# A change to a kernel

A Trainium2 kernel in raw Bass. Each change is traced through the code before it is run; then its result is given, and at the end why.

## The inputs

From the reference program:

~~~python
D_MODEL = 2048
BATCH = 1
SEQ = 256
DEPTH = 1
N_Q_HEADS = 16
N_KV_HEADS = 4
Q_GROUP = N_Q_HEADS // N_KV_HEADS
HEAD_DIM = 128
WINDOW = 128
BLOCK = 128
ATTN_WIDTH = N_Q_HEADS * HEAD_DIM
KV_WIDTH = N_KV_HEADS * HEAD_DIM
SSM_WIDTH = D_MODEL // 2
SSM_GROUP = 16
SSM_GROUPS = SSM_WIDTH // SSM_GROUP
SSM_STATE = 64
DT_MIN = 1e-3
DT_MAX = 1e-1
PEER_HEADS = 8
N_KEYS = 128
N_EXPERTS = N_KEYS * N_KEYS
PEER_QDIM = 256
PEER_HALF = PEER_QDIM // 2
PEER_TOPK = 16
PEER_TOKEN_BLOCK = 128
RMS_EPS = 1e-6
IN_WIDTH = ATTN_WIDTH + 2 * KV_WIDTH + SSM_WIDTH + 2 * D_MODEL
IN_SPLITS = (ATTN_WIDTH, ATTN_WIDTH + KV_WIDTH, ATTN_WIDTH + 2 * KV_WIDTH,
             ATTN_WIDTH + 2 * KV_WIDTH + SSM_WIDTH,
             ATTN_WIDTH + 2 * KV_WIDTH + SSM_WIDTH + D_MODEL)
MIX_WIDTH = D_MODEL
ATTN_WIDTH_2 = MIX_WIDTH // 2
REC_WIDTH = MIX_WIDTH - ATTN_WIDTH_2
N_ATTN_HEADS = 8
V_HEAD_DIM = ATTN_WIDTH_2 // N_ATTN_HEADS
QK_NOPE_DIM = 128
QK_ROPE_DIM = 64
Q_BLOCK = 128
def setup_inputs(seed=0):
    out = dict(first_inputs(seed))
    for name, value in second_inputs(seed + 1).items():
        if name != "x":
            out[name + "_2"] = value
    return out
def setup_inputs(seed=0):
    import zlib
    import numpy as np
    out = dict(_drawn_inputs(seed))
    spreads = {}
    factors = {'mix_norm_g': 3.569,
     'q_norm_g': 6.414,
     'k_norm_g': 6.442,
     'attn_sink': 3.943,
     'ssm_a_re': 64.0,
     'q_norm_g_2': 2.703,
     'k_head_norm_g_2': 2.68,
     'b_rgate_2': 6.192,
     'b_igate_2': 2.901,
     'ffn_norm_g_2': 7.547,
     'ssm_b_re': 2.902,
     'ssm_b_im': 2.893,
     'ssm_c_re': 2.805,
     'ssm_c_im': 2.923,
     'ffn_norm_g': 4.398,
     'conv_b_2': 3.257,
     'attn_out_norm_g_2': 2.903,
     'rec_out_norm_g_2': 2.909}
    for name, (base, spread) in spreads.items():
        noise = np.random.default_rng([zlib.crc32(name.encode()), seed]).standard_normal(out[name].shape)
        drawn = base * np.exp(spread * noise) if base else spread * noise
        out[name] = __import__('jax').numpy.asarray(drawn.astype(out[name].dtype))
    for name, factor in factors.items():
        out[name] = (out[name] * factor).astype(out[name].dtype)
    return out
~~~

## The kernel

This version passes the check below. Parts that the changes do not touch are left out, as marked.

~~~python
from contextlib import ExitStack
import numpy as np
import concourse.bass as bass
from concourse import mybir
F32 = mybir.dt.float32
I32 = mybir.dt.int32
U32 = mybir.dt.uint32
ALU = mybir.AluOpType
ACT = mybir.ActivationFunctionType
AX = mybir.AxisListType.X
ds = bass.ds
P = 128
T = 256
NT = T // P
D = 2048
KD = D // P
SLOTS = 8
SLOT = 2048
KS = 4
EPS = 1e-6
# ... lines 21 to 28 left out
NKEY, TOPK, PH = 128, 16, 8
# ... lines 30 to 34 left out
DENSE = 32
SKIP = 32768
Q_LORA, KV_LORA, ROPE, NH2 = 512, 256, 64, 8
NOPE = 128
QKD = NOPE + ROPE
W_C = Q_LORA + KV_LORA + ROPE
# ... lines 41 to 46 left out
R_U, R_QKV, R_GATE, R_GLU, R_AO, R_WO, R_PQ = 0, 1, 4, 8, 10, 12, 14
R_IN2, R_MID, R_WO2, R_PQ2 = 16, 19, 20, 22
B_U, B_QKV, B_GLU, B_AO, B_WO, B_PQ = 0, 1, 8, 12, 14, 16
B_IN2, B_UQ, B_WO2, B_PQ2 = 20, 23, 27, 31
# ... lines 51 to 54 left out
def uses(b, r):
    return r + MORE_USES[b] if isinstance(r, int) and r >= R_IN2 else r
# ... lines 57 to 61 left out
        self.eng, self.sem, self.n = eng, sem, 0
# ... lines 63 to 66 left out
    def wait(self, upto=None):
# ... lines 68 to 70 left out
    def link(self, ins):
        self.add(ins)
        self.wait()
# ... lines 74 to 83 left out
def turned_at(n):
    u, g = divmod(n, GRP)
    return 2 * u + g // 8 if u and g % 8 == 7 and 2 * u + g // 8 < UNITS else None
GATE_T = 8
# ... lines 88 to 97 stand in the diff
        def sb(name, cols, dt=F32):
            return ctx.enter_context(nc.sbuf_tensor(name, [P, cols], dt))
        def sem(name):
            return ctx.enter_context(nc.semaphore(name))
        wring = sb("wring", SLOTS * SLOT)
        big = sb("big", SLOTS * SLOT)
        xs = sb("xs", NT * D)
# ... lines 105 to 111 stand in the diff
        h = hs[:, :].rearrange("p (t c) -> p t c", t=NT)
        hT = ht[:, :].rearrange("p (k n) -> p k n", k=KD)
# ... lines 114 to 117 left out
        ident = cn[:, 0:128]
# ... lines 119 to 126 left out
        stat = cn[:, 602:634]
        iota16 = cn[:, 128:144]
        ones_c = cn[:, 636:637]
        par = cn[:, 640:752]
        tok_mod = cn[:, 752:760]
# ... lines 132 to 149 stand in the diff
        tb_evac = sem("tb_evac")
# ... lines 151 to 191 left out
        x_ready = sem("x_ready")
# ... lines 193 to 213 left out
        acc_used = sem("row_sums_used")
# ... lines 215 to 219 left out
        du_evac = sem("dense_up_evacuated")
# ... lines 221 to 230 left out
        par_loaded = sem("par_loaded")
# ... lines 232 to 238 stand in the diff
        c_rms = sem("latent_rms")
# ... lines 240 to 244 left out
        lru_act = sem("lru_activated")
# ... lines 246 to 255 stand in the diff
        s2_done = sem("scores2_done")
# ... lines 257 to 268 left out
        gain = sc[:, 0:D]
# ... lines 270 to 298 left out
        NB = 3
# ... lines 300 to 374 left out
        msq2, rms2, rs2 = sm2[:, 0:34], sm2[:, 34:66], sm2[:, 66:98]
# ... lines 376 to 389 left out
        def _(sp):
            def fill(b, src, r):
                if not (isinstance(r, int) and r == 0):
                    sp.wait_ge(wused[b], uses(b, r))
                n = src.shape[1] * src.shape[2]
                dst = wslot[:, b, 0:n].rearrange("p (k n) -> p k n", k=src.shape[1])
                sp.dma_start(dst, src).then_inc(wfull[b], 16)
            def fill_round(w, r, col):
                for b in range(SLOTS):
# ... lines 399 to 405 stand in the diff
            with sp.Fori(0, 4) as i:
                fill_round(w_in, i + R_GATE, i * 1024 + 4096)
            with sp.Fori(0, 2) as i:
                for b in range(SLOTS):
# ... lines 410 to 472 left out
        def _(pool):
# ... lines 474 to 527 left out
            def fetch(layer, m, table, index):
                slot_free(layer, m)
                pool.indirect_dma_start(
                    out=gslot[:, m % RING, :], out_offset=None, in_=table[0],
# ... lines 532 to 538 stand in the diff
                                  allow_small_or_imprecise_dtypes=True))
                st.link(pool.affine_select(out=below, in_=below, compare_op=ALU.is_gt, fill=0.0, base=0,
                                           pattern=[[-1, P]], channel_multiplier=1))
                pool.sem_inc(pop_const, 1)
# ... lines 543 to 558 left out
            pool.wait_ge(x_ready, 16)
            for i in range(ROPE // 2):
# ... lines 561 to 573 stand in the diff
        def _(pe):
            def dense_slot(b, r, lhs, used, kt=KD, w_cols=512):
                g, per = b // 4, kt // KS
                if b % per == 0 and used is not None:
                    pe.wait_ge(pair_evac[g if per == 4 else (b // 2) % 2], used)
                pair = g if per == 4 else (b // 2) % 2
                pe.wait_ge(wfull[b], uses(b, r) * 16 + 16)
                for kk in range(KS):
                    k = (b % per) * KS + kk
                    for t in range(NT):
                        mm = pe.matmul(dense_bank[2 * pair + t][:, 0:w_cols], lhs[:, k, t * P:(t + 1) * P],
                                       wslot[:, b, kk * w_cols:(kk + 1) * w_cols], start=(k == 0),
                                       stop=(k == kt - 1))
                mm.then_inc(wused[b], 1)
            def dense_slot_T(b, r, rhs, used):
# ... lines 589 to 592 left out
                for kk in range(KS):
                    k = (b % 4) * KS + kk
                    for c in range(4):
                        mm = pe.matmul(dense_bank[2 * g + c // 2][:, (c % 2) * T:(c % 2 + 1) * T],
# ... lines 597 to 599 left out
            batches = [0]
            def transpose_tiles(src, ready, level):
                for t in range(NT):
                    pe.wait_ge(ready, level + t + 1)
                    for kk in range(4):
                        n = batches[0]
                        if n >= 2:
                            pe.wait_ge(tb_evac, n - 1)
                        for j in range(4):
                            c = (kk * 4 + j) * P
# ... lines 610 to 624 stand in the diff
            tr.then_inc(sp_t, 1)
            def b_times_u(k, m):
                pe.wait_ge(bu_used, k * 8 + 2 * m + 2)
                for part in range(2):
                    for s in (2 * m, 2 * m + 1):
                        q, d = q_and_d(s)
                        rows = slice(32 * q, 32 * q + 32)
                        mm = pe.matmul(mb[s % 2][:, part * T:(part + 1) * T], b_t[rows, d, part, :],
# ... lines 633 to 739 left out
            with pe.Fori(0, 2) as i:
                for b in range(SLOTS):
# ... lines 742 to 753 stand in the diff
                tr.then_inc(keys_t, 1)
            def key_scores(layer, b_pq, i):
                pe.wait_ge(pair_evac[i % 4 // 2], 2 * b_pq + 2 * (i // 4) + i % 2 + 1)
# ... lines 757 to 759 left out
                for t in range(NT):
                    mm = pe.matmul(mb[i % 2][:, t * P:(t + 1) * P], pqT[:, i % 3, t * P:(t + 1) * P],
                                   keyT[i // PH][:, i % PH, :], start=True, stop=True)
                mm.then_inc(sk_done, 1)
            def sum_squares(layer, part):
                pe.wait_ge(pop_dve, 5 * layer + part + 1)
                for t in range(NT):
                    for hd in range(4 * part, 4 * part + 4):
                        mm = pe.matmul(tb[0][:, 0:P], ones_m, squares[:, t, hd, :], start=(part == t == hd == 0),
# ... lines 769 to 771 left out
            def turn_sums(layer):
                pe.wait_ge(pop_dve, 5 * layer + 3)
                pe.transpose(tb[1][:, 0:P], pop, ident).then_inc(pop_pe, 1)
            def list_product(layer):
                pe.wait_ge(pop_dve, 5 * layer + 4)
                pe.matmul(tb[1][:, P:P + DENSE], ones_m, sub(rHT), start=True, stop=True).then_inc(pop_pe, 1)
            def turn_early(n):
                pe.wait_ge(spread_ready, n + 1)
                pe.matmul(tb[0][:, 256:256 + GRP], sub(rCA)[:, 0:P], tok_div, start=True, stop=True).then_inc(turned, 1)
            def query_chunk(layer, r_pq, b_pq, i):
                b, r = query_slot(i, r_pq)
# ... lines 783 to 798 stand in the diff
                        pe.wait_ge(pop_const, layer + 1)
                        sum_squares(layer, 0)
                    elif (i, part) == (8, 2):
                        sum_squares(layer, 1)
                    elif (i, part) == (9, 1):
                        turn_sums(layer)
                    elif (i, part) == (9, 3):
                        list_product(layer)
# ... lines 807 to 814 stand in the diff
                pe.wait_ge(sk_evac, CHUNKS * (layer + 1))
            def down_quarter(layer, i):
                r, part = divmod(i, 4)
                bank = dense_out[r // 2 % 2]
                if part == 0:
                    pe.wait_ge(sdn_full[r % 2], 16 * (layer * (DENSE // 2) + r // 2 + 1))
                    if r % 2 == 0 and r >= 4:
                        pe.wait_ge(dd_evac, layer * (DENSE // 2) + r // 2 - 1)
                for k in range(4 * part, 4 * part + 4):
                    mm = pe.matmul(bank[:, (r % 2) * T:(r % 2 + 1) * T], sdn[:, r % 2, k * P:(k + 1) * P], hT[:, k, :],
# ... lines 825 to 889 left out
            def expert_products(layer):
# ... lines 891 to 894 left out
                for u in range(UNITS + 1):
                    for g in range(GRP):
# ... lines 897 to 909 left out
                        for i in range(quarter_at(n), quarter_at(n + 1)):
# ... lines 911 to 916 stand in the diff
                pe.wait_ge(gates_loaded, 32)
                pe.wait_ge(xc_ready, 1)
                for hh in range(NH2):
                    if hh >= 2:
                        pe.wait_ge(gate_act, 2 * (hh - 1))
                    for g in range(2):
# ... lines 923 to 934 stand in the diff
                if b == 4:
                    lru_gates()
                dense_slot_T(b, R_IN2 + 2, hT, 2 * (B_IN2 + 2))
            pe.wait_ge(c_ready, 1)
            for t in range(NT):
                for n_tr, lo in ((4, 0), (2, 4)):
                    n = batches[0]
                    pe.wait_ge(tb_evac, n - 1)
# ... lines 943 to 974 left out
            with pe.Fori(0, NH2 // 2) as i2:
# ... lines 976 to 998 left out
                for e in range(2):
# ... lines 1000 to 1002 left out
                    for n, (t, key) in enumerate(((0, 0), (1, 0), (1, 1))):
                        mm = pe.matmul(dense_bank[e][:, t * P:(t + 1) * P], head_v[e][:, key, :],
                                       prob2T[e][:, n * P:(n + 1) * P], start=(n == 0), stop=(n != 1),
                                       skip_group_check=True)
                    mm.then_inc(o2_done, 1)
            for b in (6, 7):
# ... lines 1009 to 1026 stand in the diff
                        n = batches[0]
                        act.wait_ge(tb_filled, n + 1)
                        act.activation(hT[:, kk * 4:(kk + 1) * 4, t * P:(t + 1) * P],
# ... lines 1030 to 1042 stand in the diff
            act.dma_start(step2, a["ssm_log_step"].rearrange("l d (g two) -> (l d g) two",
# ... lines 1044 to 1114 left out
            def attention_head(j, g, r, used):
# ... lines 1116 to 1144 left out
                act.wait_ge(glu_used, used)
                for t in range(NT):
                    act.activation(glu_sg[:, t, :], dense_bank[2 + t][:, :], ACT.Sigmoid).then_inc(pair_evac[1], 1)
# ... lines 1148 to 1151 left out
            evac_tiles()
            def peer_soft(u, b):
# ... lines 1154 to 1166 stand in the diff
                                   tb[n % 2][:, :], ACT.Copy).then_inc(keys_evac, 1)
                for i in range(CHUNKS):
                    b, r = query_slot(i, r_pq)
                    act.wait_ge(wused[b], r + 1)
                    if i >= 3:
                        act.wait_ge(sk_done, CHUNKS * layer + i - 2)
                    act.activation(pqT[:, i % 3, :], dense_bank[i % 4][:, 0:T], ACT.Copy).then_inc(
                        pair_evac[i % 4 // 2], 1)
                    act.wait_ge(sk_done, CHUNKS * layer + i + 1)
                    act.activation(score_of[:, :, i % PH, i // PH, :],
                                   mb[i % 2][:, 0:T].rearrange("p (t c) -> p t c", t=NT), ACT.Copy).then_inc(sk_evac, 1)
                    if i in (9, 10):
                        peer_soft(layer * UNITS + i - 9, i - 9)
# ... lines 1180 to 1208 left out
            def peer_units(layer):
                base = layer * UNITS
                for u in range(UNITS):
                    for k in range(TOPK):
# ... lines 1213 to 1218 left out
                            copy_gates(layer, gate_batch_at(n) // 2)
# ... lines 1220 to 1229 stand in the diff
                src = (a[name][0].rearrange("j (k p) -> (j k) p", p=P) if name == "conv_w_2"
                       else a[name][0].rearrange("(k p) -> k p", p=P))
# ... lines 1232 to 1244 stand in the diff
            act.activation(trig, ang, ACT.Sin, scale=TWO_PI_BELOW).then_inc(trig_ready, 1)
# ... lines 1246 to 1248 left out
            act.activation(lp[:, 8:16], lp[:, 0:8], ACT.Exp, scale=-1.0).then_inc(lam_act, 1)
# ... lines 1250 to 1252 left out
            act.wait_ge(c_msq, 1)
# ... lines 1254 to 1292 left out
            def up_evac(b):
                act.wait_ge(wused[b], uses(b, R_MID) + 1)
                dst, col = (q2f, b * 512) if b < 3 else (kv2f, (b - 3) * 512)
                for t in range(NT):
                    act.activation(dst[:, t, col:col + 512], dense_bank[2 * (b % 2) + t][:, :],
                                   ACT.Copy).then_inc(pair_evac[b % 2], 1)
# ... lines 1299 to 1305 left out
            act.wait_ge(pair_evac[1], 2 * B_WO2 - 2)
# ... lines 1307 to 1314 stand in the diff
                for e in range(2):
                    j = i2 * 2 + e
                    act.wait_ge(o2_done, j + 1)
                    hj = ds(j, 1)
# ... lines 1319 to 1329 left out
                for e in range(2):
                    j = i2 * 2 + e
                    act.wait_ge(nm2_ready, j + 3)
                    for t, (lo, hi) in enumerate(tile_keys):
                        act.activation(prob2[e][:, lo:hi], prob2[e][:, lo:hi], ACT.Exp, bias=att[e][0][:, t:t + 1],
                                       accum_out=att[e][1][:, t:t + 1]).then_inc(p2_exp, 1)
                for e in range(2):
                    j = i2 * 2 + e
                    act.wait_ge(pt2_done, j + 1)
# ... lines 1339 to 1345 stand in the diff
            st = Steps(v, dve)
            v.sem_inc(bu_used, 2)
            v.sem_inc(de_ready, 2)
            v.sem_inc(y_evac, 1)
# ... lines 1350 to 1369 stand in the diff
            v.wait_ge(ssm_loaded, 48)
# ... lines 1371 to 1547 left out
            with v.Fori(0, 2) as i:
                for g in range(2):
                    v.wait_ge(wused[4 * g + 3], i + R_AO + 1)
                    for t in range(NT):
                        m = proj[:, t, ds(i * 1024 + (C_GA + g * 512), 512)]
                        v.tensor_tensor(m, dense_bank[2 * g + t][:, :], m, ALU.mult).then_inc(pair_evac[g], 1)
                    v.wait_ge(pair_evac[g], i * 2 + (2 * B_AO + 2))
                    for t in range(NT):
                        m = proj[:, t, ds(i * 1024 + (C_GA + g * 512), 512)]
                        gb = proj[:, t, ds(i * 1024 + (C_GB + g * 512), 512)]
                        st.add(v.tensor_tensor(m, m, gb, ALU.add))
                    st.wait()
# ... lines 1560 to 1576 stand in the diff
                c = 16 * s
# ... lines 1578 to 1717 left out
            def take_gates(layer, b):
                v.wait_ge(gate_done, layer * GRP + b + 1)
                if b == 0:
                    v.wait_ge(dd_evac, (layer + 1) * (DENSE // 2))
                w = dense_w[:, :, b * 16:(b + 1) * 16]
                v.tensor_tensor(w, gate_bank[:, 0:16 * DENSE].rearrange("p (n r) -> p r n", r=DENSE), w,
# ... lines 1724 to 1730 stand in the diff
                rank_keys(layer)
# ... lines 1732 to 1740 left out
                for u in range(UNITS + 1):
                    for k in range(TOPK):
# ... lines 1743 to 1769 left out
                            add_row_sums(layer, 0, 3)
# ... lines 1771 to 1788 stand in the diff
                st.add(v.tensor_scalar(a0[:, t, :], inv_freq, pos_f[:, t:t + 1], None, ALU.mult))
# ... lines 1790 to 1869 left out
            def branch_mean(n):
                v.wait_ge(sums_done, 2 * n + 1)
                v.tensor_scalar(stat[:, 24 + 2 * n:26 + 2 * n], mb[0][:, 0:2], 1.0 / REC, EPS, ALU.mult,
                                ALU.add).then_inc(sums_done, 1)
# ... lines 1874 to 1886 stand in the diff
            branch_mean(0)
            q2f = big[:, 5760:8832]
            rope_k = c2[:, :, Q_LORA + KV_LORA:W_C]
# ... lines 1890 to 1896 left out
            st.add(v.tensor_reduce(msq2[:, 16:32], qk2_sq[:, 0:2048].rearrange("p (r c) -> p r c", c=NOPE), AX,
                                   ALU.add))
# ... lines 1899 to 1906 stand in the diff
            st.link(v.tensor_tensor(q_rows, q_rows, rs2[:, 0:16].unsqueeze(2).broadcast_to([P, 16, QKD]), ALU.mult))
# ... lines 1908 to 1925 left out
            for (p, q_, op, lo) in ((k1, k2, ALU.subtract, 0), (k2, k1, ALU.add, half)):
                st.add(v.tensor_tensor(u0, p, trig[:, 1], ALU.mult))
                st.link(v.tensor_tensor(u1, q_, trig[:, 0], ALU.mult))
                st.link(v.tensor_tensor(krr[:, :, lo:lo + half], u0, u1, op))
            v.tensor_tensor(krh, krr.unsqueeze(2).broadcast_to([P, NT, NH2, ROPE]),
                            rs2[:, 16:32].rearrange("p (t h) -> p t h", t=NT).unsqueeze(3)
# ... lines 1932 to 1938 stand in the diff
            with v.Fori(0, NH2 // 2) as i2:
# ... lines 1940 to 1954 left out
                for e in range(2):
                    j = i2 * 2 + e
                    v.wait_ge(o2_done, j + 3)
                    v.tensor_copy(hT[:, ds(j, 1), :].rearrange("p a n -> p (a n)"),
                                  dense_bank[e][:, 0:T]).then_inc(o2_evac, 1)
# ... lines 1960 to 1962 left out
            branch_to_x(0, 3)
            branch_mean(1)
# ... lines 1965 to 1976 stand in the diff
# ... lines 1977 to 1996 left out
~~~

## The check

Each version is built for the chip and then run in the instruction-level simulator with its race detector on. The run must end, and the outputs must be finite and agree with the reference within bounds. A version can fail by a data race, a semaphore race, a deadlock, NaN or inf, wrong values, a read of memory that it has not written, or a refusal by the build. The simulator fills memory that was never written with NaN and refuses most reads of bytes that still belong to an earlier tile.

## Change 1, to the kernel above

~~~diff
--- before.py
+++ after.py
@@ -88,10 +88,11 @@
 GATE_N = P // GATE_T
 GATE_AT = {101 + 2 * i: i for i in range(GATE_N)} | {136 + 2 * i: GATE_N + i for i in range(GATE_N)}
 FIRST_UP = 169
+NORM_2 = 269
 def gate_batch_at(n):
     return GATE_AT.get(n)
 def up_part_at(n):
-    return min(max(n - FIRST_UP, 0) * 3 // 2, 4 * DENSE)
+    return min(max(n - FIRST_UP, 0) * 4 // 3, 4 * DENSE)
 def two_blocks(nc, a, out):
     ctx = ExitStack()
     with ctx:
@@ -105,7 +106,7 @@
         hs = sb("hs", NT * D)
         ht = sb("ht", KD * T)
         sc = sb("sc", 7168)
-        cn = sb("cn", 912)
+        cn = sb("cn", 976)
         wslot = wring[:, :].rearrange("p (s c) -> p s c", s=SLOTS)
         gslot = big[:, :].rearrange("p (s c) -> p s c", s=SLOTS)
         x = xs[:, :].rearrange("p (t c) -> p t c", t=NT)
@@ -132,18 +133,23 @@
         tok_div = cn[:, 760:776]
         col_mask = cn[:, 776:904].rearrange("p (r c) -> p r c", r=4)
         row_a = cn[:, 904:912]
+        gain_cols = cn[:, 912:976]
+        gain_rows = sc[0:64, 2048:2176]
         psum = [ctx.enter_context(nc.psum_tensor(f"bank{i}", [P, 512], F32)) for i in range(8)]
         dense_bank = psum[0:4]
         tb = psum[4:6]
         mb = psum[6:8]
-        x_loaded = sem("x_loaded")
+        x_loaded = [sem(f"x_loaded{t}") for t in range(NT)]
         small_loaded = sem("small_loaded")
         wfull = [sem(f"wfull{b}") for b in range(SLOTS)]
         wused = [sem(f"wused{b}") for b in range(SLOTS)]
         pair_evac = [sem(f"pair_evac{g}") for g in range(2)]
         consts_ready = sem("consts_ready")
         gain_loaded = sem("gain_loaded")
-        msq_ready = sem("msq_ready")
+        gain_turned = sem("gain_turned")
+        squares_ready = sem("squares_summed")
+        diag_ready = sem("row_scales_ready")
+        tile0_done = sem("first_tile_done")
         rms_ready = sem("rms_ready")
         h_ready = sem("h_ready")
         tb_filled = sem("tb_filled")
@@ -232,7 +238,6 @@
         par_t = sem("par_transposed")
         par_ready = sem("par_ready")
         rope_loaded = sem("rope_loaded")
-        inv_ready = sem("inv_freq_ready")
         ang_ready = sem("angles_ready")
         trig_ready = sem("trig_ready")
         c_msq = sem("latent_msq")
@@ -246,10 +251,7 @@
         lru_dve = sem("lru_elementwise")
         lam_act = sem("lambda_exp")
         lam_dve = sem("lambda_decay")
-        qk2_msq = sem("qk2_msq")
-        qk2_rms = sem("qk2_rms")
         qk2_ready = sem("qk2_ready")
-        causal_ready = sem("causal_ready")
         hd_copied = sem("head_copied")
         hd_t = sem("head_transposed")
         hd_tevac = sem("head_t_evacuated")
@@ -399,7 +401,7 @@
                     k = (b % 4) * KS
                     fill(b, w[:, k:k + KS, ds(col + (b // 4) * 512, 512)], r)
             for t in range(NT):
-                sp.dma_start(x[:, t, :], a["x"][0, t * P:(t + 1) * P, :]).then_inc(x_loaded, 16)
+                sp.dma_start(x[:, t, :], a["x"][0, t * P:(t + 1) * P, :]).then_inc(x_loaded[t], 16)
             fill_round(w_in, R_U, 3072)
             with sp.Fori(0, 3) as i:
                 fill_round(w_in, i + R_QKV, i * 1024)
@@ -532,7 +534,7 @@
                     in_offset=bass.IndirectOffsetOnAxis(ap=index, axis=0),
                     bounds_check=NKEY * NKEY - 1, oob_is_err=False).then_inc(row_full[m % RING], 16)
             def popularity_constants(layer):
-                pool.wait_ge(h_ready, 4 * (layer + 1))
+                pool.wait_ge(h_ready, 2 * (layer + 1))
                 st.add(pool.memset(ones_m, 1.0))
                 st.add(pool.memset(below, 1.0))
                 st.link(pool.iota(chan, pattern=[[0, 1]], base=0, channel_multiplier=1,
@@ -561,13 +563,13 @@
                 st.add(pool.memset(inv_freq[:, i:i + 1], float(
                     np.float32(ROPE_THETA) ** np.float32(-i / np.float32(ROPE // 2)))))
             st.wait()
-            pool.sem_inc(inv_ready, 1)
-            pool.wait_ge(qk2_msq, 1)
+            pool.sem_inc(consts_ready, 1)
+            pool.wait_ge(c_msq, 2)
             st.link(pool.memset(causal, 0.0))
             for lo in (0, 2 * P):
                 st.link(pool.affine_select(out=causal[:, lo:lo + P], in_=causal[:, lo:lo + P], compare_op=ALU.is_ge,
                                            fill=-HUGE, base=0, pattern=[[-1, P]], channel_multiplier=1))
-            pool.sem_inc(causal_ready, 1)
+            pool.sem_inc(consts_ready, 1)
             popularity_constants(1)
             gathers(1, a["peer_u_2"], a["peer_v_2"])
         @block.tensor
@@ -610,15 +612,49 @@
                             tr = pe.transpose(tb[n % 2][:, j * P:(j + 1) * P], src[:, t, c:c + P], ident)
                         tr.then_inc(tb_filled, 1)
                         batches[0] += 1
+            def scaled_tile(m, t, kk):
+                n = batches[0]
+                pe.wait_ge(diag_ready, 2 * m + t + 1)
+                if n >= 2:
+                    pe.wait_ge(tb_evac, n - 1)
+                for j in range(4):
+                    c = (kk * 4 + j) * P
+                    mm = pe.matmul(tb[n % 2][:, j * P:(j + 1) * P], x[:, t, c:c + P], h[:, t, 0:P], start=True,
+                                   stop=True)
+                mm.then_inc(tb_filled, 1)
+                batches[0] += 1
+            def slots_by_tile(bs, r, lhs, used, kt, bank):
+                pe.wait_ge(pair_evac[bank // 2], used)
+                for t in range(NT):
+                    for b in bs:
+                        if t == 0:
+                            pe.wait_ge(wfull[b], uses(b, r) * 16 + 16)
+                        for kk in range(KS):
+                            k = (b - bs[0]) * KS + kk
+                            mm = pe.matmul(dense_bank[bank + t][:, :], lhs[:, k, t * P:(t + 1) * P],
+                                           wslot[:, b, kk * 512:(kk + 1) * 512], start=(k == 0), stop=(k == kt - 1))
+                        if t == 0 and b == bs[-1]:
+                            mm.then_inc(tile0_done, 1)
+                        elif t:
+                            mm.then_inc(wused[b], 1)
+                            yield b - bs[0]
             pe.wait_ge(consts_ready, 1)
+            pe.wait_ge(gain_loaded, 64)
+            pe.transpose(mb[0][:, 0:64], gain_rows, ident[0:64, 0:64]).then_inc(gain_turned, 1)
             pe.sem_inc(bt_done, 1)
             pe.sem_inc(bu_done, 2)
             pe.sem_inc(y_done, 1)
             pe.sem_inc(o_done, 2)
-            transpose_tiles(h, h_ready, 0)
-            pe.wait_ge(tb_evac, 8)
+            for kk in range(4):
+                scaled_tile(0, 0, kk)
+            scaled_tile(0, 1, 0)
+            scaled_tile(0, 1, 1)
             for b in range(SLOTS):
+                if b < 4:
+                    pe.wait_ge(tb_evac, 5 + b)
                 dense_slot_T(b, R_U, hT, None)
+                if b < 2:
+                    scaled_tile(0, 1, b + 2)
             pe.wait_ge(sp_done, 1)
             for j, w in enumerate((6, 7, 8, 9)):
                 tr = pe.transpose(tb[0][:, j * 64:(j + 1) * 64], pw[w], ident[0:64, 0:64])
@@ -742,12 +778,17 @@
                     dense_slot(b, i + R_AO, hT, i * 2 + 2 * B_AO)
             transpose_tiles(proj[:, :, C_GA:C_GA + D], merged_ready, 0)
             pe.wait_ge(tb_evac, 16)
-            with pe.Fori(0, 2) as i:
-                for b in range(SLOTS):
-                    dense_slot(b, i + R_WO, hT, i * 2 + 2 * B_WO)
+            for c in range(4):
+                i, g = divmod(c, 2)
+                for s in slots_by_tile(range(4 * g, 4 * g + 4), R_WO + i, hT, 2 * (B_WO + i), KD, 2 * g):
+                    if c == 3 and s in (1, 2):
+                        scaled_tile(1, 0, 2 * s - 2)
+                        scaled_tile(1, 0, 2 * s - 1)
             def turn_keys(layer, n):
                 if n >= 2:
                     pe.wait_ge(keys_evac, 4 * layer + n - 1)
+                else:
+                    pe.wait_ge(tb_evac, batches[0] - 1 + n)
                 for j in range(4):
                     i = n * 4 + j
                     tr = pe.transpose(tb[n % 2][:, j * P:(j + 1) * P], key_n[:, i % PH, i // PH, :], ident)
@@ -783,16 +824,22 @@
                 pe.wait_ge(pair_evac[i % 4 // 2], 2 * b_pq + (2 * (i // 4) + i % 2 - 1 if i >= 4 else 0))
                 pe.wait_ge(wfull[b], 16 * r + 16)
                 for part in range(4):
+                    if i == 0:
+                        pe.wait_ge(tb_evac, batches[0] - (1, 1, 1, 0)[part])
                     for k in range(4 * part, 4 * part + 4):
                         mm = pe.matmul(dense_bank[i % 4][:, 0:T], wslot[:, b, k * P:(k + 1) * P], hT[:, k, :],
                                        start=(k == 0), stop=(k == KD - 1))
                     if part == 3:
                         mm.then_inc(wused[b], 1)
-                    if i == 0:
-                        if part == 0:
+                    if i == 0 and part < 2:
+                        scaled_tile(2 * layer + 1, 1, part + 2)
+                    elif i == 0:
+                        if part == 2:
                             pe.wait_ge(keys_loaded, 32 * (layer + 1))
-                        turn_keys(layer, part)
-                    elif part == 0:
+                        turn_keys(layer, part - 2)
+                    elif i == 1 and part < 2:
+                        turn_keys(layer, part + 2)
+                    elif part == (2 if i == 1 else 0):
                         key_scores(layer, b_pq, i - 1)
                     elif (i, part) == (6, 1):
                         pe.wait_ge(keys_evac, 4 * layer + 4)
@@ -807,8 +854,8 @@
                     elif i in (11, 13) and part == 2:
                         turn_early(layer * UNITS + i // 2 - 5)
             def peer_scores(layer, r_pq, b_pq):
-                transpose_tiles(h, h_ready, 2 + 4 * layer)
-                pe.wait_ge(tb_evac, batches[0])
+                scaled_tile(2 * layer + 1, 1, 0)
+                scaled_tile(2 * layer + 1, 1, 1)
                 for i in range(CHUNKS):
                     query_chunk(layer, r_pq, b_pq, i)
                 key_scores(layer, b_pq, CHUNKS - 1)
@@ -911,6 +958,11 @@
                             down_quarter(layer, i)
                         for i in range(up_part_at(n), up_part_at(n + 1)):
                             up_part(layer, i)
+                        if layer == 0 and n in (NORM_2, NORM_2 + 1):
+                            if n == NORM_2:
+                                pe.wait_ge(du_evac, 8)
+                            scaled_tile(2, 0, 2 * (n - NORM_2))
+                            scaled_tile(2, 0, 2 * (n - NORM_2) + 1)
             peer_scores(0, R_PQ, B_PQ)
             expert_products(0)
             def lru_gates():
@@ -923,12 +975,29 @@
                         mm = pe.matmul(mb[hh % 2][:, g * T:(g + 1) * T], w_gates[:, g, hh, :], xcT[:, hh, :],
                                        start=(g == 0), stop=True, skip_group_check=True)
                     mm.then_inc(gate_mm, 1)
+            def in2_tile(t, g):
+                cols = 512 if g == 0 else W_C - 512
+                for b in range(4 * g, 4 * g + 4):
+                    pe.wait_ge(wfull[b], uses(b, R_IN2) * 16 + 16)
+                    for kk in range(KS):
+                        k = (b - 4 * g) * KS + kk
+                        mm = pe.matmul(dense_bank[2 * g + t][:, 0:cols], hT[:, k, t * P:(t + 1) * P],
+                                       wslot[:, b, kk * cols:(kk + 1) * cols], start=(k == 0), stop=(k == KD - 1))
+                    if t:
+                        mm.then_inc(wused[b], 1)
+            pe.wait_ge(tb_evac, batches[0])
+            pe.wait_ge(acc_used, 20)
+            in2_tile(0, 0)
+            pe.wait_ge(acc_used, 32)
+            in2_tile(0, 1)
+            for kk in range(4):
+                scaled_tile(2, 1, kk)
             pe.wait_ge(par_loaded, 16 * 7)
             pe.transpose(mb[0][:, 0:80], par_rows, ident[0:80, 0:80]).then_inc(par_t, 1)
-            transpose_tiles(h, h_ready, 4)
             pe.wait_ge(tb_evac, batches[0])
-            for b in range(SLOTS):
-                dense_slot(b, R_IN2, hT, 2 * B_IN2, w_cols=512 if b < 4 else W_C - 512)
+            for g in range(2):
+                pe.wait_ge(pair_evac[g], 2 * B_IN2)
+                in2_tile(1, g)
             for b in range(SLOTS):
                 dense_slot_T(b, R_IN2 + 1, hT, 2 * (B_IN2 + 1))
             for b in range(SLOTS):
@@ -1009,18 +1078,28 @@
                 dense_slot(b, R_WO2, hT[:, 8:16, :], 2 * B_WO2 + 2, kt=8)
             branch_sums(att_sq, 2)
             pe.wait_ge(mixed_ready, 2)
-            for b in range(SLOTS):
-                dense_slot(b, R_WO2 + 1, hT, 2 * B_WO2 + 4 + (b // 4) * 2, kt=8)
+            for c in range(4):
+                for s in slots_by_tile(range(2 * c, 2 * c + 2), R_WO2 + 1, hT, 2 * B_WO2 + 4 + (c // 2) * 2, 8,
+                                       2 * (c % 2)):
+                    if c == 3 and s == 0:
+                        for kk in range(4):
+                            scaled_tile(3, 0, kk)
             peer_scores(1, R_PQ2, B_PQ2)
             expert_products(1)
         @block.scalar
         def _(act):
             st = Steps(act, acs)
+            batches = [0]
             def norm_rms(m):
                 for t in range(NT):
-                    act.wait_ge(msq_ready, 2 * m + t + 1)
-                    act.activation(stat[:, 4 + t:5 + t], stat[:, 2 + t:3 + t], ACT.Sqrt).then_inc(rms_ready, 1)
-            batches = [0]
+                    if m == 0 and t == 1:
+                        act.wait_ge(x_loaded[1], 16)
+                        st.link(act.activation(h[:, 1, :], x[:, 1, :], ACT.Square, accum_out=stat[:, 1:2]))
+                    else:
+                        act.wait_ge(squares_ready, 2 * m + t + (m == 0))
+                    act.activation(stat[:, 4 + t:5 + t], stat[:, t:t + 1], ACT.Sqrt, scale=1.0 / D,
+                                   bias=stat[:, 8 + t:9 + t]).then_inc(rms_ready, 1)
+                batches[0] += 8
             def evac_tiles():
                 for t in range(NT):
                     for kk in range(4):
@@ -1030,13 +1109,14 @@
                                        tb[n % 2][:, :].rearrange("p (k n) -> p k n", k=4),
                                        ACT.Copy).then_inc(tb_evac, 1)
                         batches[0] += 1
-            act.dma_start(gain, a["mix_norm_g"][0].partition_broadcast(P)).then_inc(gain_loaded, 16)
+            for m, name in enumerate(("mix_norm_g", "ffn_norm_g", "mix_norm_g_2", "ffn_norm_g_2")):
+                act.dma_start(gain_rows[16 * m:16 * m + 16, :],
+                              a[name][0].rearrange("(k p) -> k p", p=P)).then_inc(gain_loaded, 16)
             act.dma_start(ssm_d, a["ssm_d"][0].rearrange("(k p) -> p k", p=P),
                           allow_slow_non_contiguous=True).then_inc(small_loaded, 16)
             act.dma_start(sink, a["attn_sink"][0].partition_broadcast(P)).then_inc(small_loaded, 16)
             act.sem_inc(bt_evac, 1)
             norm_rms(0)
-            evac_tiles()
             for dst, name in ((pw[0], "ssm_a_re"), (pw[1], "ssm_a_im")):
                 act.dma_start(dst, a[name].rearrange("l d (g two) n -> (l d g) (two n)",
                                                      two=2)).then_inc(ssm_loaded, 16)
@@ -1154,13 +1234,11 @@
                 act.wait_ge(topk_v, u + 1)
                 act.activation(sub(rGT)[:, b * TOPK:(b + 1) * TOPK], sub(rTP)[:, b * TOPK:(b + 1) * TOPK], ACT.Exp,
                                bias=sub(rSS)[:, b:b + 1], accum_out=sub(rSS)[:, 2 + b:3 + b]).then_inc(topk_e, 1)
-            def peer_head(layer, g, keys, r_pq, gain_after):
-                act.wait_ge(x_ready, gain_after)
+            def peer_head(layer, g, keys, r_pq):
                 act.dma_start(gain, g.partition_broadcast(P)).then_inc(gain_loaded, 16)
                 for s in range(2):
                     act.dma_start(key_n[:, :, s, :], keys[s].rearrange("h k d -> k h d")).then_inc(keys_loaded, 16)
                 norm_rms(1 + 2 * layer)
-                evac_tiles()
                 for n in range(4):
                     act.wait_ge(keys_t, 4 * layer + n + 1)
                     act.activation(keyT[n // 2][:, n % 2 * 4:n % 2 * 4 + 4, :].rearrange("p j c -> p (j c)"),
@@ -1220,10 +1298,8 @@
                         if gate_batch_at(n + 1) is not None:
                             second_one_hots(layer, gate_batch_at(n + 1))
                     row_gelu(base + u, u % 2)
-            peer_head(0, a["ffn_norm_g"][0], (a["peer_sub_keys_1"][0], a["peer_sub_keys_2"][0]), R_PQ, 8)
+            peer_head(0, a["ffn_norm_g"][0], (a["peer_sub_keys_1"][0], a["peer_sub_keys_2"][0]), R_PQ)
             peer_units(0)
-            act.wait_ge(x_ready, 16)
-            act.dma_start(gain, a["mix_norm_g_2"][0].partition_broadcast(P)).then_inc(gain_loaded, 16)
             rows = 0
             for name in ("conv_w_2", "conv_b_2", "b_rgate_2", "b_igate_2", "lru_lambda_2", "attn_out_norm_g_2",
                          "rec_out_norm_g_2"):
@@ -1232,13 +1308,14 @@
                 n = src.shape[0]
                 act.dma_start(par_rows[rows:rows + n, :], src).then_inc(par_loaded, 16)
                 rows += n
+            norm_rms(2)
+            act.wait_ge(x_ready, 16)
             for dst, name in ((g_cq, "q_norm_g_2"), (g_ckv, "kv_norm_g_2"), (g_qh, "q_head_norm_g_2"),
                               (g_kh, "k_head_norm_g_2")):
                 act.dma_start(dst, a[name][0].partition_broadcast(P)).then_inc(rope_loaded, 16)
             act.dma_start(pos_i, a["positions_2"][0].rearrange("(t p) -> p t", p=P),
                           allow_slow_non_contiguous=True).then_inc(rope_loaded, 16)
-            norm_rms(2)
-            evac_tiles()
+            act.wait_ge(tb_evac, batches[0])
             for g, name in enumerate(("w_rgate_2", "w_igate_2")):
                 act.dma_start(w_gates[:, g], a[name][0].rearrange("h i j -> i h j")).then_inc(gates_loaded, 16)
             act.wait_ge(ang_ready, 1)
@@ -1307,8 +1384,8 @@
             act.sem_inc(pair_evac[1], 2)
             act.wait_ge(sums_done, 2)
             act.activation(stat[:, 28:30], stat[:, 24:26], ACT.Sqrt).then_inc(branch_rms, 1)
-            act.wait_ge(qk2_msq, 1)
-            act.activation(rms2, msq2[:, 0:32], ACT.Sqrt).then_inc(qk2_rms, 1)
+            act.wait_ge(c_msq, 2)
+            act.activation(rms2, msq2[:, 0:32], ACT.Sqrt).then_inc(c_rms, 1)
             act.wait_ge(qk2_ready, 1)
             act.sem_inc(hd_tevac, 2)
             with act.Fori(0, NH2 // 2) as i2:
@@ -1339,7 +1416,7 @@
                     act.activation(prob2T[e], tb[e][:, 0:W_S], ACT.Copy).then_inc(pt2_evac, 1)
             act.wait_ge(sums_done, 4)
             act.activation(stat[:, 30:32], stat[:, 26:28], ACT.Sqrt).then_inc(branch_rms, 1)
-            peer_head(1, a["ffn_norm_g_2"][0], (a["peer_keys_1_2"][0], a["peer_keys_2_2"][0]), R_PQ2, 24)
+            peer_head(1, a["ffn_norm_g_2"][0], (a["peer_keys_1_2"][0], a["peer_keys_2_2"][0]), R_PQ2)
             peer_units(1)
         @block.vector
         def _(v):
@@ -1350,20 +1427,45 @@
             v.sem_inc(nmax_ready, 2)
             v.sem_inc(o_evac, 2)
             v.sem_inc(glu_used, 2)
-            def norm(m):
+            batches = [0]
+            def add_eps():
                 for t in range(NT):
-                    st.link(v.tensor_tensor_reduce(h[:, t, :], x[:, t, :], x[:, t, :], 1.0, 0.0, ALU.mult, ALU.add,
-                                                   stat[:, t:t + 1]))
-                    v.tensor_scalar(stat[:, 2 + t:3 + t], stat[:, t:t + 1], 1.0 / D, EPS, ALU.mult,
-                                    ALU.add).then_inc(msq_ready, 1)
-                v.wait_ge(gain_loaded, 16 * (m + 1))
+                    st.link(v.tensor_scalar(stat[:, 8 + t:9 + t], ones_c, EPS, None, ALU.mult))
+            def squares_of(t, lo, hi):
+                return v.tensor_tensor_reduce(h[:, t, lo:hi], x[:, t, lo:hi], x[:, t, lo:hi], 1.0, 0.0, ALU.mult, ALU.add,
+                                              stat[:, t:t + 1])
+            def first_squares():
                 for t in range(NT):
-                    v.wait_ge(rms_ready, 2 * m + t + 1)
-                    st.link(v.reciprocal(stat[:, 6 + t:7 + t], stat[:, 4 + t:5 + t]))
-                    v.scalar_tensor_tensor(h[:, t, :], x[:, t, :], stat[:, 6 + t:7 + t], gain, ALU.mult,
-                                           ALU.mult).then_inc(h_ready, 1)
-            v.wait_ge(x_loaded, 32)
-            norm(0)
+                    st.link(squares_of(t, 0, 1536))
+                    st.link(v.tensor_scalar(stat[:, 8 + t:9 + t], stat[:, t:t + 1], 1.0 / D, EPS, ALU.mult, ALU.add))
+            def row_scales(m, t):
+                v.wait_ge(rms_ready, 2 * m + t + 1)
+                st.link(v.reciprocal(stat[:, 6 + t:7 + t], stat[:, 4 + t:5 + t]))
+                v.tensor_scalar(h[:, t, 0:P], ident, stat[:, 6 + t:7 + t], None, ALU.mult).then_inc(diag_ready, 1)
+            def take_tile(m, t):
+                for kk in range(4):
+                    n, col = batches[0], 16 * m + 4 * kk
+                    v.wait_ge(tb_filled, n + 1)
+                    v.tensor_tensor(hT[:, kk * 4:(kk + 1) * 4, t * P:(t + 1) * P],
+                                    tb[n % 2][:, :].rearrange("p (k n) -> p k n", k=4),
+                                    gain_cols[:, col:col + 4].unsqueeze(2).broadcast_to([P, 4, P]),
+                                    ALU.mult).then_inc(tb_evac, 1)
+                    batches[0] += 1
+            def normed(layer, t):
+                v.wait_ge(gain_loaded, 16 * (5 + layer))
+                v.wait_ge(diag_ready, 4 * layer + 3 + t)
+                v.scalar_tensor_tensor(h[:, t, :], x[:, t, :], stat[:, 6 + t:7 + t], gain, ALU.mult,
+                                       ALU.mult).then_inc(h_ready, 1)
+            v.wait_ge(consts_ready, 1)
+            add_eps()
+            v.wait_ge(gain_turned, 1)
+            st.link(v.tensor_copy(gain_cols, mb[0][:, 0:64]))
+            v.wait_ge(x_loaded[0], 16)
+            squares_of(0, 0, D).then_inc(squares_ready, 1)
+            row_scales(0, 0)
+            take_tile(0, 0)
+            row_scales(0, 1)
+            take_tile(0, 1)
             a_re, a_im = pw[0], pw[1]
             bcast = lambda i: step2.unsqueeze(2).broadcast_to([64, 2, 64])
             v.wait_ge(sp_act, 1)
@@ -1560,17 +1662,28 @@
                 v.sem_inc(turn_over, 1)
                 st.clear()
             v.sem_inc(merged_ready, 2)
-            def add_to_x(r):
-                with v.Fori(0, 2) as i:
-                    for g in range(2):
-                        v.wait_ge(wused[4 * g + 3], i + r + 1)
-                        for t in range(NT):
-                            xc = x[:, t, ds(i * 1024 + g * 512, 512)]
-                            v.tensor_tensor(xc, dense_bank[2 * g + t][:, :], xc, ALU.add).then_inc(pair_evac[g], 1)
-            add_to_x(R_WO)
-            for g in range(2):
-                v.wait_ge(pair_evac[g], 2 * B_PQ)
-            v.sem_inc(x_ready, 8)
+            def piece_to_x(c, t):
+                i, g = divmod(c, 2)
+                if t == 0:
+                    v.wait_ge(tile0_done, c + 1)
+                else:
+                    v.wait_ge(wused[4 * g + 3], R_WO + i + 1)
+                xc = x[:, t, c * 512:(c + 1) * 512]
+                v.tensor_tensor(xc, dense_bank[2 * g + t][:, :], xc, ALU.add).then_inc(pair_evac[g], 1)
+                v.wait_ge(pair_evac[g], 2 * (B_WO + i) + t + 1)
+            def pieces_and_norm(layer, piece):
+                for c in range(3):
+                    for t in range(NT):
+                        piece(c, t)
+                first_squares()
+                for t in range(NT):
+                    piece(3, t)
+                    squares_of(t, 1536, D).then_inc(squares_ready, 1)
+                    row_scales(2 * layer + 1, t)
+                    take_tile(2 * layer + 1, t)
+                    normed(layer, t)
+            batches[0] += 8
+            pieces_and_norm(0, piece_to_x)
             def choose_keys(layer, u, s):
                 val, iu = sub(rV), usub(rIU)
                 src, alt = kscore[:, u * 256 + s * P:u * 256 + (s + 1) * P], sub(rW2)[:, s * P:(s + 1) * P]
@@ -1724,7 +1837,9 @@
                                 ALU.mult).then_inc(gate_evac, 1)
             def peer_units(layer):
                 base = layer * UNITS
-                v.wait_ge(h_ready, 4 * (layer + 1))
+                if layer == 0:
+                    add_eps()
+                v.wait_ge(h_ready, 2 * (layer + 1))
                 choose_keys(layer, 0, 0)
                 square_scores(layer, 0)
                 square_scores(layer, 1)
@@ -1771,18 +1886,24 @@
                         for c in range(4):
                             if up_part_at(n - 1) < DENSE * (c + 1) <= up_part_at(n):
                                 add_dense(layer, c)
+                        if layer == 0 and n == NORM_2 - 1:
+                            squares_of(0, 0, D).then_inc(squares_ready, 1)
+                            row_scales(2, 0)
+                        elif layer == 0 and n == NORM_2 + 1:
+                            take_tile(2, 0)
                     if u < UNITS:
                         spread_weights(base + u, u)
                     st.clear()
                 add_row_sums(layer, 1, 3)
                 v.wait_ge(x_rows, 32 * (layer + 1))
                 v.wait_ge(x_dense, 8 * (layer + 1))
-            norm(1)
             peer_units(0)
-            v.sem_inc(x_ready, 8)
-            norm(2)
+            v.sem_inc(x_ready, 16)
+            squares_of(1, 0, D).then_inc(squares_ready, 1)
+            row_scales(2, 1)
+            take_tile(2, 1)
             v.wait_ge(rope_loaded, 16 * 5)
-            v.wait_ge(inv_ready, 1)
+            v.wait_ge(consts_ready, 2)
             st.link(v.tensor_copy(pos_f, pos_i))
             a0, a1, n0 = ang[:, 0], ang[:, 1], rnd[:, 0]
             for t in range(NT):
@@ -1874,13 +1995,21 @@
             def branch_rs(n):
                 v.wait_ge(branch_rms, n + 1)
                 st.link(v.reciprocal(stat[:, 24 + 2 * n:26 + 2 * n], stat[:, 28 + 2 * n:30 + 2 * n]))
+            def branch_piece(n, c, t):
+                if n and t == 0:
+                    v.wait_ge(tile0_done, 5 + c)
+                else:
+                    v.wait_ge(wused[2 * c + 1], uses(2 * c + 1, R_WO2) + n + 1)
+                xc = x[:, t, c * 512:(c + 1) * 512]
+                v.scalar_tensor_tensor(xc, dense_bank[2 * (c % 2) + t][:, :],
+                                       stat[:, 24 + 2 * n + t:25 + 2 * n + t], xc, ALU.mult,
+                                       ALU.add).then_inc(pair_evac[c % 2], 1)
             def branch_to_x(n, c):
-                v.wait_ge(wused[2 * c + 1], uses(2 * c + 1, R_WO2) + n + 1)
                 for t in range(NT):
-                    xc = x[:, t, c * 512:(c + 1) * 512]
-                    v.scalar_tensor_tensor(xc, dense_bank[2 * (c % 2) + t][:, :],
-                                           stat[:, 24 + 2 * n + t:25 + 2 * n + t], xc, ALU.mult,
-                                           ALU.add).then_inc(pair_evac[c % 2], 1)
+                    branch_piece(n, c, t)
+            def second_piece(c, t):
+                branch_piece(1, c, t)
+                v.wait_ge(pair_evac[c % 2], 2 * B_WO2 + 4 + 2 * (c // 2) + t + 1)
             gain_branch(recT, rec_sq, 0)
             v.wait_ge(pair_evac[0], 2 * B_WO2)
             v.wait_ge(pair_evac[1], 2 * B_WO2)
@@ -1899,8 +2028,8 @@
             st.link(v.tensor_reduce(msq2[:, 32:34], krr, AX, ALU.add))
             mk = msq2[:, 16:32].rearrange("p (t h) -> p t h", t=NT)
             st.link(v.tensor_tensor(mk, mk, msq2[:, 32:34].unsqueeze(2).broadcast_to([P, NT, NH2]), ALU.add))
-            v.tensor_scalar(msq2[:, 0:32], msq2[:, 0:32], 1.0 / QKD, EPS, ALU.mult, ALU.add).then_inc(qk2_msq, 1)
-            v.wait_ge(qk2_rms, 1)
+            v.tensor_scalar(msq2[:, 0:32], msq2[:, 0:32], 1.0 / QKD, EPS, ALU.mult, ALU.add).then_inc(c_msq, 1)
+            v.wait_ge(c_rms, 2)
             st.add(v.tensor_scalar(g_qh, g_qh, float(QKD ** -0.5), None, ALU.mult))
             st.link(v.reciprocal(rs2, rms2))
             q_rows = q2.rearrange("p t h c -> p (t h) c")
@@ -1932,7 +2061,7 @@
                             .broadcast_to([P, NT, NH2, ROPE]), ALU.mult).then_inc(qk2_ready, 1)
             branch_to_x(0, 1)
             branch_to_x(0, 2)
-            v.wait_ge(causal_ready, 1)
+            v.wait_ge(consts_ready, 3)
             v.sem_inc(nm2_ready, 2)
             v.sem_inc(o2_evac, 2)
             st.clear()
@@ -1965,12 +2094,8 @@
             branch_rs(1)
             v.wait_ge(pair_evac[0], 2 * B_WO2 + 4)
             v.wait_ge(pair_evac[1], 2 * B_WO2 + 4)
-            for c in range(4):
-                branch_to_x(1, c)
-            for g in range(2):
-                v.wait_ge(pair_evac[g], 2 * B_PQ2)
-            v.sem_inc(x_ready, 8)
-            norm(3)
+            batches[0] += 4
+            pieces_and_norm(1, second_piece)
             peer_units(1)
 def kernel(**inputs):
     import concourse.bacc as _bacc
~~~

### Trace

1. The hunks in order.
   - Constants: `NORM_2 = 269`; `up_part_at` slope 3/2 becomes 4/3.
   - `cn` grows from 912 to 976 columns for `gain_cols`; `gain_rows` is `sc[0:64, 2048:2176]`.
   - Semaphores: `x_loaded` split by tile; `gain_turned`, `squares_ready`, `diag_ready`, `tile0_done` added; `inv_ready`, `qk2_msq`, `qk2_rms`, `causal_ready` folded into `consts_ready`, `c_msq`, `c_rms`.
   - Pool: the counts it waits for.
   - PE: `scaled_tile` (x times a diagonal), `slots_by_tile`, `in2_tile`, a new order for keys and query chunks.
   - ACT: sqrt with scale and bias, no norm evacuation, the gain wait on `x_ready` dropped, parameter loads earlier.
   - DVE: diagonals, `take_tile` into `hT`, pieces of x, an early norm of tile 0 inside the expert loop.

2. Batch counters. PE makes batches 0-7 in norm 0, 8-15 for merged, 16-23 in norm 1, 24-31 in norm 2, four for the latent, then 36-43. DVE counts 8, adds 8 for merged, reaches 24 and 32, adds 4, and ends at 44. ACT adds 8 per `norm_rms`. All three agree. For PE batch 6, `tb_evac >= 5` frees `tb[0]`, last used by batch 4.

3. Norm 0. Is `gain_rows` loaded before its transpose? `pe.wait_ge(gain_loaded, 64)` covers four DMAs at 16 each. The result is [128, 64] in `mb[0]`; DVE waits `gain_turned` and copies it. The later gains wait for 80 and 96, which is `16 * (5 + layer)`. Columns 48-63 serve m=3. PE cannot overwrite `mb[0]` before the copy, because its next work waits `diag_ready >= 1`, later on DVE.

4. `squares_ready`: norm 0 gives one increment, as ACT squares tile 1 itself. ACT waits 1, then 2, 3, then 4, 5, then 6, 7, from `2 * m + t + (m == 0)`. Bias columns 8 and 9 hold EPS from `add_eps`, or partial mean plus EPS from `first_squares`; the square root's argument is right in both. `row_scales` waits `rms_ready`, so the diagonal is written after the squares pass over `h`.

5. R_U round: slot b, for b below 4, reads k from 4b to 4b+3 for both tiles. The waits are 5, 6, 7, 8, so tile 1's chunk b is in place. Chunks 2 and 3 are issued after b=0 and b=1. No circle forms.

6. WO. For c=3 the t=0 pass ends with `tile0_done` 4; DVE adds piece (3,0), squares it and makes diagonal 3. PE asks for it at s=1 and s=2 of the t=1 pass. `take_tile(1, 0)` writes only columns 0-127 of `hT`, while PE still reads 128-255. Tile 1 is taken after the final `wused`. Piece waits are `2 * (B_WO + i) + t + 1`: 29, 30, 31, 32 per pair, and 32 is `2 * B_PQ`. For WO2, `tile0_done >= 5 + c` and `2 * B_WO2 + 4 + ...` fit likewise.

7. Query chunk 0: before the loop batches is 22. Part 0 waits 21, part 1 waits 22, part 2 waits 23, part 3 waits 24, matching the chunks read. `turn_keys` 0 and 1 need 23 and 24, which free `tb[0]` and `tb[1]`. Turns 2 and 3 fall in chunk 1, and `key_scores` 0 in its part 2. ACT evacuates the four keys before chunk 0; PE needs chunk 0's evacuation only after turn 3. That ends without deadlock.

8. Merged semaphores: DVE alone raises `c_msq` in the printed lines, ACT `c_rms`, Pool `consts_ready` at its second and third steps. Each threshold has one cause.

9. Early norm of tile 0 in the expert loop. `up_part_at(264)` is 126 and `up_part_at(265)` is 128, so DVE reaches `add_dense(layer, 3)` at n=265. At n=268 it runs `squares_of(0, 0, D)`, reading all of `x[:, 0, :]`. Which wait precedes it? The printed lines between are only the `add_dense` loop and `if layer == 0 and n == NORM_2 - 1:`. DVE waits for `x_rows` and `x_dense` only at the tail: `v.wait_ge(x_rows, 32 * (layer + 1))` and `v.wait_ge(x_dense, 8 * (layer + 1))`. For tile 1 the tail waits stand before `squares_of(1, 0, D)`; for tile 0 nothing corresponding is printed.

10. Does DVE's own order settle it? The Trainium skill, on VectorE, states that the DRAIN after every vector instruction does not make a same-engine read-after-write safe and that a semaphore removes the stale read. The new code follows that elsewhere: `piece_to_x` ends in `v.wait_ge(pair_evac[g], ...)` before the squares read x. The bodies of `add_dense` and `add_row_sums` are left out, as are the loop's other steps, so a covering wait there cannot be excluded. Yet the tail waits would be superfluous if those helpers waited for their own writes.

11. PE at n=269 waits `du_evac >= 8` and then `diag_ready >= 5`. That protects the banks and the diagonal. Its read of x as the stationary operand comes behind the same two waits, and `du_evac` is a different count from `x_dense`. DVE blocks at n=268 for `rms_ready`; ACT reaches `norm_rms(2)` after its own last unit without needing DVE's last sixteen trips in the printed lines, so this is no deadlock.

12. `in2_tile`: banks 0 and 2 wait `acc_used` 20 and 32; banks 1 and 3 also wait `pair_evac >= 2 * B_IN2`. Both `hT` tiles are covered by `tb_evac`. The number of `acc_used` increments per layer is in lines left out.

13. Loads moved on ACT: `par_rows` is now filled before `act.wait_ge(x_ready, 16)`, and the FFN gain and keys without waiting for x. The merged evacuation and `sums_done` 4 order earlier readers of layers 0 and 1. The place of `par_rows` is left out, so this stays open but unshown.

14. Weighing: counters, banks and deadlock checks close. The one access that no printed line orders is the read of `x[:, 0, :]` at n=268 after the row and dense sums that write it. The forecast is a data race there, held with moderate confidence because the helper bodies are unseen.

Verdict before the run: it fails with a data race (chance of passing: 45 in 100).

### Result

The version passed the check. It also gave the right result on a Trainium2 chip.

## Why change 1 passed

A near version failed with a data race:

~~~text
RaceCondition: Single-core race (core 0)
READ(hs) without proper synchronization with prior op WRITE(hs) which is DVE instruction #1190, but this READ is only synchronized with DVE instructions through #1185.
Prior Instruction I-22433 : DVE TensorScalarPtr wait:S[row_scales_ready]>=3 out=[dt.float32@hs_set:[[4096, 128], [1, 2048]]] in=[dt.float32@xs_set:[[4096, 128], [1, 2048]], dt.float32@cn_set+608:[[976, 128], [1, 1]], dt.float32@sc_set:[[7168, 128], [1, 2048]]] op0=AluOpType.mult reverse0=False op1=AluOpType.mult reverse1=False apply_transpose=False is_tensor_scalar_addr=False is_scalar_tensor_tensor=True is_tensor_tensor_scan=False negate_second_output=False  update:S[h_ready]++1
[cut]
~~~

From that version to this one:

~~~diff
--- before.py
+++ after.py
@@ -838,8 +838,8 @@
                             pe.wait_ge(keys_loaded, 32 * (layer + 1))
                         turn_keys(layer, part - 2)
-                    elif part == 0:
+                    elif i == 1 and part < 2:
+                        turn_keys(layer, part + 2)
+                    elif part == (2 if i == 1 else 0):
                         key_scores(layer, b_pq, i - 1)
-                    elif i == 1 and part < 3:
-                        turn_keys(layer, part + 1)
                     elif (i, part) == (6, 1):
                         pe.wait_ge(keys_evac, 4 * layer + 4)
@@ -1683,4 +1683,5 @@
                     take_tile(2 * layer + 1, t)
                     normed(layer, t)
+            batches[0] += 8
             pieces_and_norm(0, piece_to_x)
             def choose_keys(layer, u, s):
@@ -2094,4 +2095,5 @@
             v.wait_ge(pair_evac[0], 2 * B_WO2 + 4)
             v.wait_ge(pair_evac[1], 2 * B_WO2 + 4)
+            batches[0] += 4
             pieces_and_norm(1, second_piece)
             peer_units(1)
~~~

The fragile place is the reuse of `h[:, t, 0:P]`. It holds the diagonal that PE reads in `scaled_tile`, and `normed` then overwrites the whole of `h[:, t, :]`. No direct wait joins that read to that overwrite. The order runs through `take_tile`: `v.wait_ge(tb_filled, n + 1)` with `n` from DVE's own batch count.

PE's merged transposes use batches 8 to 15 without DVE. `batches[0] += 8` therefore starts norm 1 at 16, and `take_tile(1, 0)` waits for 17 to 20, which PE reaches only after its four diagonal products.

The near version lacked that line, so DVE waited for 9 to 12, already reached, and `normed(0, 0)` could run first. The other hunk moves key turns and scores in query chunk 1, which PE issues after these products, so it does not bear on this race. The message names exactly that write: wait `row_scales_ready` >= 3, `cn_set+608` (the scale in `stat`), update `h_ready`. It does not name the reader. PE's `scaled_tile(1, 0, ...)` is likely: it waits `diag_ready` 3, and DVE #1185 to #1190 fits one diagonal, four `take_tile` products, then `normed`. The rule, from the message, is that a read must be synchronised with the prior write.

`batches[0] += 4` does the same in layer 1 for the four latent batches; a failure there was not run. The version passed on the chip too.

The trace in hindsight. Step 10 went wrong, and step 14 built the forecast on it. Step 9's counts and its reading of the printed lines hold; it suspected `squares_of(0, 0, D)` at `NORM_2 - 1` because the waits on `x_rows` and `x_dense` stand at the tail. Step 10 assumed that those waits would be superfluous if the helpers waited for their own writes. Both helpers do wait for their own writes, in lines left out, so the waits after `add_row_sums(layer, 1, 3)` and before `squares_of(1, 0, D)` are superfluous on DVE, and nothing follows from them for tile 0. Tile 0's last row sum, by its arguments `add_row_sums(layer, 0, 3)`, stands inside the loop; what orders it before the read at n=268 is in lines left out. The tail waits were thus no evidence of a missing wait for tile 0, and the pass shows no race there.

Step 2 recounts correctly, including DVE's 8 for merged and 4 for the latent, but used this only as agreement of totals. Step 6 followed `take_tile(1, 0)` into `hT` and never asked what keeps `normed` from overwriting the diagonal in `h`. The skipped counts are what order it. The other printed counts hold.

To carry over. When an engine keeps its own count of batches that other engines also produce, check each skipped batch, since a low count turns its wait into one already met and exposes the buffer rewritten next. A later wait does not show that an earlier access lacks one.
